# A change to a kernel

A Trainium2 kernel in raw Bass. Each change is traced through the code before it is run; then its result is given, and at the end why.

## The inputs

From the reference program:

~~~python
D_MODEL = 1024
BATCH = 1
SEQ = 512
DEPTH = 1
POOL_WIDTH = D_MODEL // 2
POOL_WINDOWS = (2, 4, 8, 16)
N_POOL_GROUPS = len(POOL_WINDOWS)
POOL_GROUP = POOL_WIDTH // N_POOL_GROUPS
HEAD_DIM = 64
N_HEADS = (D_MODEL // 2) // HEAD_DIM
N_KV = 2
HEADS_PER_KV = N_HEADS // N_KV
Q_WIDTH = N_HEADS * HEAD_DIM
KV_WIDTH = N_KV * HEAD_DIM
CMP_STRIDE = 16
CMP_BLOCK = 2 * CMP_STRIDE
CMP_HIDDEN = 4 * HEAD_DIM
SLC_BLOCK = 64
N_SELECT = 16
WINDOW = 512
Q_BLOCK = SLC_BLOCK
ALIBI_MAX = 8.0
MIX_SIZES = (POOL_WIDTH, Q_WIDTH, KV_WIDTH, KV_WIDTH, KV_WIDTH, KV_WIDTH, KV_WIDTH, KV_WIDTH, 3 * N_HEADS, 2 * D_MODEL)
MIX_IN = sum(MIX_SIZES)
V_SLOTS = (3, 5, 7)
D_FF = 2816
ALPHA = (2.0 * DEPTH) ** 0.25
BETA = (8.0 * DEPTH) ** -0.25
LN_EPS = 1e-5
NEG = -1e30
FORCE = 1e9
kernel_name = 'hybrid_pool_nsa_macaron_block'
~~~

The reference program's inputs, by name, type and shape:

~~~text
x: float32 [1, 512, 1024]
c: float32 [1, 1024]
ln_in_g: float32 [1024]
ln_in_b: float32 [1024]
w_ada: float32 [1, 1024, 9216]
b_ada: float32 [1, 9216]
ffn1_w_in: float32 [1, 1024, 5632]
ffn1_w_out: float32 [1, 2816, 1024]
ln1_g: float32 [1, 1024]
ln1_b: float32 [1, 1024]
w_mix_in: float32 [1, 1024, 3864]
pool_w: float32 [1, 4, 128, 128]
pool_scale: float32 [1, 512]
cmp_pos_k: float32 [1, 32, 64]
cmp_k_w1: float32 [1, 2048, 256]
cmp_k_w2: float32 [1, 256, 64]
cmp_pos_v: float32 [1, 32, 64]
cmp_v_w1: float32 [1, 2048, 256]
cmp_v_w2: float32 [1, 256, 64]
w_branch_a: float32 [1, 512, 1024]
w_branch_b: float32 [1, 512, 1024]
w_mix_out: float32 [1, 1024, 1024]
ln2_g: float32 [1, 1024]
ln2_b: float32 [1, 1024]
ffn2_w_in: float32 [1, 1024, 5632]
ffn2_w_out: float32 [1, 2816, 1024]
ln3_g: float32 [1, 1024]
ln3_b: float32 [1, 1024]
~~~

## The kernel

This version passes the check below. Parts that the changes do not touch are left out, as marked.

~~~python
import math
from contextlib import ExitStack
import numpy as np
import concourse.bass as bass
from concourse import mybir
F32 = mybir.dt.float32
F32R = mybir.dt.float32r
ALU = mybir.AluOpType
ACT = mybir.ActivationFunctionType
AX = mybir.AxisListType
P = 128
D = 1024
T = 512
KT = D // P
TT = T // P
F = 2816
FT = F // P
HEADS, HEAD = 8, 64
GROUPS = 2
HPG = HEADS // GROUPS
STRIDE = 16
N_CMP = T // STRIDE - 1
# ... lines 23 to 27 left out
NEG = -1e30
EPS = 1e-5
ALPHA = 2.0 ** 0.25
# ... lines 31 to 44 left out
C_BADA, C_LNG, C_LNB, C_PSCALE, C_C = 0, 72, 104, 136, 140
N_COLS = 148
LNS = 4
P_OFF = [0, 128, 384, 768]
P_LEN = 1280
# ... lines 50 to 56 stand in the diff
O_HHI = O_X + 4 * KT * T
O_HLO = O_HHI + 4 * KT * T
O_RAW = O_HLO + 4 * KT * T
# ... lines 60 to 62 left out
O_ACC = O_ADARAW + 3 * 2048
O_SCR = O_ACC + 3 * 4096
O_REGION = O_SCR + 4 * 2048
O_CONST = O_REGION + 2 * FT * 4 * T
# ... lines 67 to 73 stand in the diff
            return nc.alloc_sbuf_tensor_at(name, shape, dt, offset=offset)
        ctx.enter_context(nc.sbuf_tensor("whole", [P, 53200], F32))
        X = at("X", [P, KT, T], O_X)
        h_hi = at("h_hi", [P, KT, T], O_HHI, F32R)
        h_lo = at("h_lo", [P, KT, T], O_HLO, F32R)
# ... lines 79 to 81 left out
        ada_raw = at("ada_raw", [P, 3, 512], O_ADARAW)
        acc = at("acc", [P, 3, 1024], O_ACC)
        scr = at("scr", [P, 4, T], O_SCR)
# ... lines 85 to 91 stand in the diff
        V = at("V", [P, 2, TT, P], R + 12288)
        vT = at("vT", [P, 2, T], R + 16384)
        w1v = at("w1v", [P, PAIRS, 256], R)
# ... lines 95 to 119 left out
        ident = at("ident", [P, P], o)
        ones = at("ones", [P, P], o + 512)
        VC = at("VC", [P, P], o + 1024)
        colv = at("colv", [P, N_COLS], o + 1536)
        ada = at("ada", [P, 72], o + 2144)
        mod = at("mod", [P, 6, 8], o + 2432)
        cact = at("cact", [P, 8], o + 2624)
# ... lines 127 to 131 left out
        colp = at("colp", [P, 24], o + 4480)
        assert o + 4576 <= 229344
        psum = ctx.enter_context(nc.psum_tensor("psum", [P, 8, T], F32))
        def bank(n, w=T):
            return psum[:, n, 0:w]
        def sem(name):
            return ctx.enter_context(nc.semaphore(name))
        raw_landed = [sem(f"raw_landed{i}") for i in range(2)]
        ada_landed = [sem(f"ada_landed{i}") for i in range(3)]
        ada0_landed = [sem(f"ada0_landed{i}") for i in range(KT)]
# ... lines 142 to 147 left out
        split_done = sem("split_done")
        panels_used = sem("panels_used")
# ... lines 150 to 152 left out
        ada_acc_start = sem("ada_acc_start")
        ada_cols = sem("ada_cols")
        ada_taken = sem("ada_taken")
# ... lines 156 to 158 left out
        q_added = sem("q_added")
        sq_done = sem("sq_done")
        stats_ready = sem("stats_ready")
# ... lines 162 to 168 stand in the diff
        std_done = sem("std_done")
        mod_ready = sem("mod_ready")
        scaled = sem("scaled")
        xhat_done = sem("xhat_done")
        h_made = sem("h_made")
        h_hi_done = sem("h_hi_done")
        h_split = sem("h_split")
        x_scaled = sem("x_scaled")
        z_done = sem("z_done")
        tanh_done = sem("tanh_done")
        gated = sem("gated")
        hidden_made = sem("hidden_made")
        act_hi_done = sem("act_hi_done")
        act_split = sem("act_split")
        kv_blocks = sem("kv_blocks")
        act_evac = sem("act_evac")
# ... lines 185 to 225 left out
        N_ADA = {1: 6, "mix": 6, 2: 2}
# ... lines 227 to 236 left out
        def _(sp):
            def panel(p, src, width=1024, slot=None):
                need(sp, split_done, p - 1)
                sp.dma_start(raw[:, slot, 0:width], src).then_inc(raw_landed[slot], 16)
            def ada_unit(phase, step, q):
                u = ADA_BASE[phase] + N_ADA[phase] * step + q
                need(sp, ada_used, u - (2 if N_ADA[phase] == 6 else 1))
                col = (ADA_CHUNK[phase] + q // 2) * 1024 + (q % 2) * 512
                sp.dma_start(ada_raw[:, q % 3, :], ada_w[step, :, col:col + 512]).then_inc(
# ... lines 246 to 264 stand in the diff
                    step(it, False)
                ob = base + IN_PANELS
                with sp.Fori(0, 2) as it:
                    for m4 in range(4):
                        off = 0
                        for j, kn in enumerate(OUT_SPLIT):
                            i = 3 * m4 + j
                            panel(ob + 12 * it + i,
                                  ffn_out[n - 1, 4 * it + m4, :, off * P:(off + kn) * P],
                                  width=kn * P, slot=i % 2)
                            off += kn
# ... lines 276 to 285 stand in the diff
                p = B_MIX + i
                if name == "poolw":
                    panel(p, pool_w[:, :], width=512, slot=p % 2)
                else:
                    panel(p, mix_w[k8, :, :], slot=p % 2)
# ... lines 291 to 298 left out
            for i in range(3 * KT):
                branch_panel(i + 2)
                for q in range(2 * (i % 3), 2 * (i % 3) + 2):
                    ada_unit("mix", i // 3, q)
            for m in range(KT):
# ... lines 304 to 311 stand in the diff
        def _(gp):
            gp.memset(ones[:, :], 1.0).then_inc(memset_done, 1)
            def split(p, slot):
                gp.wait_ge(split_hi, p + 1)
                gp.tensor_tensor(w_lo[:, slot, :], raw[:, slot % 2, :], w_hi[:, slot, :].bitcast(F32),
                                 ALU.subtract).then_inc(split_done, 1)
            def splits(start, end):
# ... lines 319 to 321 left out
                with gp.Fori(head, tail) as it:
                    for slot in range(4):
                        split(4 * it + slot, slot)
                for p in range(4 * tail, end):
# ... lines 326 to 342 stand in the diff
                ws = slice(kk * P, (kk + 1) * P)
                pe.matmul(o_, w_hi[:, wslot, ws], xh, start=first, stop=False)
                pe.matmul(o_, w_hi[:, wslot, ws], xl, start=False, stop=False)
                return pe.matmul(o_, w_lo[:, wslot, ws], xh, start=False, stop=last)
            def panel_over_h(p, wslot, b, h_wait=None):
                pe.wait_ge(split_done, p + 1)
                for k in range(KT):
                    if h_wait is not None:
# ... lines 351 to 364 stand in the diff
                    for t in range(TT):
                        ins = pe.transpose(psum[:, 6 + i, t * P:(t + 1) * P],
                                           scr[:, i, t * P:(t + 1) * P], ident[:, :])
                    ins.then_inc(stats_ready, 1)
                for i in range(2):
                    pe.wait_ge(rows_made, 2 * L + i + 1)
# ... lines 371 to 403 stand in the diff
                                k += 1
                            ins.then_inc(panels_used, 1)
                out_tiles(0)
                out_tiles(1)
                pe.wait_ge(ada_taken, ada0 + N_ADA[n] // 2)
                norm_stats(1 if n == 1 else 3)
# ... lines 410 to 426 stand in the diff
                n = MIX8.index(name)
                b = n % 2
                if n in (2, 3):
                    pe.wait_ge(kv_blocks, 4 * (n - 1))
                if n > 3:
                    pe.wait_ge(act_evac, n - 3)
                p = pidx[name]
                panel_over_h(p, p % 4, b, h_wait)
# ... lines 435 to 464 left out
            pe.wait_ge(act_evac, MIX8.index("gate") - 1)
# ... lines 466 to 471 left out
            pe.wait_ge(act_evac, MIX8.index("q3") - 1)
# ... lines 473 to 561 left out
            for m in range(KT):
# ... lines 563 to 574 left out
                pe.wait_ge(split_done, p + 1)
# ... lines 576 to 579 left out
                for k in range(4):
                    ins = product(bank(b + 3), p % 4, 4 + k, o_hi[:, k, :], o_lo[:, k, :], k == 0, k == 3)
                ins.then_inc(panels_used, 1)
            pe.wait_ge(br_mixed, KT)
            pe.wait_ge(ada_used, ADA_BASE["mix"] + 8 * N_ADA["mix"])
# ... lines 585 to 591 stand in the diff
                for k in range(KT):
                    if m == 0:
                        pe.wait_ge(br_split, k + 1)
# ... lines 595 to 601 stand in the diff
        def _(act):
            chain = [0]
            def link(ins):
                chain[0] += 1
                ins.then_inc(act_chain, 1)
                act.wait_ge(act_chain, chain[0])
            def split(p, slot, filled):
                act.wait_ge(raw_landed[slot % 2], 16 * filled)
                need(act, panels_used, p - 3)
                act.activation(w_hi[:, slot, :], raw[:, slot % 2, :], ACT.Copy).then_inc(split_hi, 1)
            todo = [0]
            def split_before(used):
                while todo[0] < min(used + 3, N_PANELS):
                    p = todo[0]
                    split(p, p % 4, p // 2 + 1)
                    todo[0] += 1
            def wait_used(used):
                split_before(used)
                act.wait_ge(panels_used, used)
            def square(L, m):
# ... lines 622 to 624 left out
                else:
                    act.wait_ge(z_done, 8 * (L - 1) + m + 1)
                if m >= 2:
                    act.wait_ge(q_added, 7 * L + max(m - 2, 1))
                act.activation(scr[:, 2 + m % 2, :], X[:, m, :], ACT.Square).then_inc(sq_done, 1)
# ... lines 630 to 671 stand in the diff
                act.wait_ge(hidden_made, cb + FT)
                act.activation(act_hi[:, FT - 1, :], scr[:, (FT - 1) % 2, :], ACT.Copy).then_inc(act_hi_done, 1)
            act.dma_start(colv[:, :], cols[:, :]).then_inc(cols_landed, 16)
            act.dma_start(ident[:, :], ident_in[:, :]).then_inc(const_landed, 16)
# ... lines 676 to 679 left out
            act.activation(cact[:, :], colv[:, C_C:C_C + 8], ACT.Tanh, scale=0.5).then_inc(c_tanh, 1)
# ... lines 681 to 689 left out
            act.wait_ge(panels_used, B_MIX)
# ... lines 691 to 696 left out
            def taken(name):
                return B_MIX + MIX.index(name) + 1
            def k8_bank(name):
                return MIX8.index(name) % 2
            for g in range(4):
                wait_used(taken(f"u{g}"))
# ... lines 703 to 706 left out
                act.activation(pads[:, g % 2, 16:528], bank(k8_bank(f"u{g}")), ACT.Copy).then_inc(act_evac, 1)
                if g >= 1:
                    act.wait_ge(pool_delta, g + 1)
                    act.activation(pool_hi[:, g - 1, :], pads[:, 2 + (g - 1) % 2, 16:528],
# ... lines 711 to 724 stand in the diff
                wait_used(taken(f"q{j}"))
                act.activation(qT[:, j, :], bank(k8_bank(f"q{j}")), ACT.Copy, scale=HEAD ** -0.5).then_inc(act_evac, 1)
            act.wait_ge(cmp_shifted, 1)
            act.activation(Pc[:, :, :, 0:N_CMP], Pc[:, :, :, 0:N_CMP], ACT.Exp).then_inc(cmp_exp, 1)
            for br, name in enumerate(("kslc", "kwin")):
                wait_used(taken(name))
                act.activation(kT[:, br, :], bank(k8_bank(name)), ACT.Copy).then_inc(act_evac, 1)
            for g in range(4):
                act.wait_ge(pool_mixed, g + 1) if g < 3 else wait_used(taken("poolw"))
                act.activation(pool_hi[:, g, :], bank(4 + g % 2), ACT.Copy,
                               scale=colv[:, C_PSCALE + g:C_PSCALE + g + 1]).then_inc(poolout_hi, 1)
            for v, name in enumerate(("vslc", "vwin")):
                wait_used(taken(name))
                act.activation(vT[:, v, :], bank(k8_bank(name)), ACT.Copy).then_inc(act_evac, 1)
# ... lines 739 to 745 left out
            def take_turned(u):
                if u >= 2:
                    act.wait_ge(o_made, u - 1)
                for gi in (0, 2):
# ... lines 750 to 752 left out
                    act.activation(PT[:, u % 2, off:off + w], bank(PT_BANK[gi], w), ACT.Copy).then_inc(turned_act, 1)
            def take_head(h):
                j, g = h % HPG, h // HPG
                act.wait_ge(o_made, 2 * h + 2)
                act.activation(o_hi[64 * g:64 * g + 64, j, :], psum[64 * g:64 * g + 64, 6 + h % 2, :],
                               ACT.Copy).then_inc(o_hi_done, 1)
# ... lines 759 to 766 left out
            for m in range(KT):
                b = 4 * (m % 2)
                for q in range(2):
# ... lines 770 to 772 left out
                    act.activation(tab[:, m % 2, q, :], bank(b + q), ACT.Tanh, scale=0.5).then_inc(br_tanh, 1)
                act.wait_ge(br_mixed, m + 1)
                act.activation(mixed_hi[:, m, :], tab[:, m % 2, 0, :], ACT.Copy).then_inc(br_hi, 1)
# ... lines 776 to 787 left out
        def _(dve):
            chain = [0]
            def link(ins):
                chain[0] += 1
                ins.then_inc(dve_chain, 1)
                dve.wait_ge(dve_chain, chain[0])
# ... lines 794 to 806 left out
            def squares(L, m):
# ... lines 808 to 813 left out
                dve.tensor_tensor(scr[:, 1, :], a, scr[:, 2 + m % 2, :], ALU.add).then_inc(q_added, 1)
            def modulation(b, chunk):
# ... lines 816 to 819 left out
                dve.tensor_tensor(ada[:, 8 * chunk:8 * chunk + 8], colp[:, 0:8],
                                  colv[:, C_BADA + 8 * chunk:C_BADA + 8 * chunk + 8],
                                  ALU.add).then_inc(ada_taken, 1)
            def norm_columns(L):
                g = colv[:, C_LNG + 8 * L:C_LNG + 8 * L + 8]
                b = colv[:, C_LNB + 8 * L:C_LNB + 8 * L + 8]
                if L < 3:
                    sh = ada[:, 24 * L:24 * L + 8]
                    sc = ada[:, 24 * L + 8:24 * L + 16]
                    link(dve.tensor_scalar(mod[:, 5, :], sc, 1.0, None, ALU.add))
                    dve.tensor_tensor(mod[:, 0, :], mod[:, 5, :], g, ALU.mult)
                    link(dve.tensor_tensor(mod[:, 1, :], mod[:, 5, :], b, ALU.mult))
                    dve.tensor_scalar(mod[:, 2, :], g, ALPHA, None, ALU.mult)
                    dve.tensor_scalar(mod[:, 3, :], b, ALPHA, None, ALU.mult)
                    dve.tensor_tensor(mod[:, 1, :], mod[:, 1, :], sh, ALU.add).then_inc(mod_ready, 1)
                else:
                    dve.tensor_scalar(mod[:, 2, :], g, 1.0, None, ALU.mult)
                    dve.tensor_scalar(mod[:, 3, :], b, 1.0, None, ALU.mult).then_inc(mod_ready, 1)
            def norm(L):
# ... lines 839 to 848 left out
                dve.tensor_scalar(st[:, 3, :], st[:, 3, :], 0.0, EPS, ALU.max, ALU.add).then_inc(var_done, 1)
# ... lines 850 to 856 left out
                for i, row in enumerate((5, 7)):
                    if i:
                        dve.wait_ge(stats_small, L + 1)
                    dve.tensor_tensor(scr[:, i, :].rearrange("p (t c) -> p t c", c=P),
                                      ident[:, :].rearrange("p (o c) -> p o c", o=1).broadcast_to([P, TT, P]),
# ... lines 862 to 876 stand in the diff
                dve.wait_ge(ada_landed[q % 3], 16 * ada_slot_count(phase, step, q))
                a = acc[:, q // 2, (q % 2) * 512:(q % 2) * 512 + 512]
                if isinstance(step, int):
                    sc = cact[:, step:step + 1]
                else:
                    sc = cact[:, bass.ds(step, 1)]
                if isinstance(step, int) and step == 0:
                    dve.tensor_scalar(a, ada_raw[:, q % 3, :], sc, None, ALU.mult).then_inc(ada_used, 1)
                else:
                    dve.wait_ge(ada_used, u - N_ADA[phase] + 1)
                    dve.scalar_tensor_tensor(a, ada_raw[:, q % 3, :], sc, a, ALU.mult, ALU.add).then_inc(ada_used, 1)
            def feed_forward(n):
                base, cb = in_base(n), chunk_base(n)
                def lo(c, b):
                    dve.wait_ge(act_hi_done, cb + c + 1)
                    if isinstance(c, int):
                        hi, lo_ = act_hi[:, c, :], act_lo[:, c, :]
                    else:
# ... lines 895 to 917 stand in the diff
                    chunk(it, 0, False)
                    chunk(it, 1, False)
# ... lines 920 to 926 stand in the diff
                        modulation(6, gate_chunk + m)
                    if m == 0:
                        dve.wait_ge(ada_taken, cols0 + 1)
                        link(dve.tensor_scalar(mod[:, 4, :], ada[:, 8 * gate_chunk:8 * gate_chunk + 8], factor,
                                               None, ALU.mult))
                    if m == 3:
                        dve.wait_ge(ada_taken, cols0 + chunks)
                        dve.wait_ge(x_scaled, 8 * L)
                        norm_columns(L)
                    dve.wait_ge(panels_used, used(m))
                    dve.wait_ge(x_scaled, 8 * (L - 1) + m + 1)
                    dve.scalar_tensor_tensor(X[:, m, :], bank(4 + m % 2), mod[:, 4, m:m + 1], X[:, m, :],
                                             ALU.mult, ALU.add).then_inc(z_done, 1)
                    if m >= 1:
                        squares(L, m - 1)
                    sums(L, m)
                squares(L, KT - 1)
# ... lines 944 to 975 stand in the diff
            norm(1)
            norm_tiles(1)
            def taken(name):
                return B_MIX + MIX.index(name) + 1
            dve.wait_ge(h_split, 16)
# ... lines 981 to 984 left out
            for kv, name in enumerate(("kc", "vc")):
                dve.wait_ge(panels_used, taken(name))
# ... lines 987 to 996 left out
            for g, w in enumerate(WINDOWS):
                dve.wait_ge(act_evac, g + 1)
# ... lines 999 to 1003 left out
                step = 2
# ... lines 1005 to 1014 left out
                dve.tensor_tensor(s[:, 16:32], head, u[:, 16:32], ALU.subtract).then_inc(pool_delta, 1)
                if g >= 1:
                    dve.wait_ge(pool_hi_done, g)
                    dve.tensor_tensor(pool_lo[:, g - 1, :], pads[:, 2 + (g - 1) % 2, 16:528],
                                      pool_hi[:, g - 1, :].bitcast(F32), ALU.subtract).then_inc(pool_split, 1)
            dve.wait_ge(pool_hi_done, 4)
            dve.tensor_tensor(pool_lo[:, 3, :], pads[:, 3, 16:528],
                              pool_hi[:, 3, :].bitcast(F32), ALU.subtract).then_inc(pool_split, 1)
# ... lines 1023 to 1029 left out
            dve.scalar_tensor_tensor(scr[0:CROWS, 0, :], sq, 1.0, hb, ALU.add, ALU.mult).then_inc(cmp_act, 1)
# ... lines 1031 to 1134 left out
            for m in range(KT):
# ... lines 1136 to 1139 left out
                for q in range(2):
                    dve.wait_ge(br_tanh, 2 * m + q + 1)
                    dve.scalar_tensor_tensor(tab[:, m % 2, q, :], tab[:, m % 2, q, :], 1.0, bank(b + 2 + q),
                                             ALU.add, ALU.mult).then_inc(br_gated, 1)
                dve.wait_ge(br_gated, 2 * m + 2)
                dve.tensor_tensor(tab[:, m % 2, 0, :], tab[:, m % 2, 0, :], tab[:, m % 2, 1, :],
                                  ALU.add).then_inc(br_mixed, 1)
# ... lines 1147 to 1155 left out
def _tiles(w):
    K, N = w.shape
    return np.ascontiguousarray(w.reshape(K // P, P, N // P, P).transpose(2, 1, 0, 3)).reshape(N // P, P, K)
def _constants():
# ... lines 1160 to 1163 left out
    end = np.arange(N_CMP) * STRIDE + 2 * STRIDE - 1
    d = t[:, None] - end[None, :]
    slopes = 2.0 ** -np.arange(1.0, HEADS + 1)
    cb = np.where(d[:, None, :] < 0, NEG, -slopes[None, :, None] * d[:, None, :]).astype(np.float32)
    cb = cb.reshape(TT, P, HEADS, N_CMP).transpose(1, 0, 2, 3)
# ... lines 1169 to 1174 left out
def _mixer_columns():
    q0, kv0, g0 = 512, 1024, 1792
    br0 = g0 + 24
    at = {f"u{g}": np.arange(P) + P * g for g in range(4)}
# ... lines 1179 to 1181 left out
        at[n] = np.arange(P) + kv0 + P * i
# ... lines 1183 to 1187 left out
def kernel(**inputs):
# ... lines 1189 to 1193 left out
    arrays = {}
    arrays["xT"] = np.ascontiguousarray(a["x"][0].T.reshape(KT, P, T).transpose(1, 0, 2))
    arrays["cols"] = np.ascontiguousarray(np.concatenate(
        [column(a["b_ada"][0])] + [column(v) for v in (a["ln_in_g"], a["ln1_g"][0], a["ln2_g"][0], a["ln3_g"][0],
# ... lines 1198 to 1205 stand in the diff
    padded = np.concatenate([a["w_mix_in"][0], np.zeros((D, 1), np.float32)], axis=1)
    arrays["mix_w"] = _tiles(padded[:, cols])
    arrays["pool_w"] = np.ascontiguousarray(a["pool_w"][0].transpose(1, 0, 2)).reshape(P, 4 * P)
    heads = np.concatenate([np.concatenate([np.arange(64) + 64 * j, np.arange(64) + 64 * (4 + j)]) for j in range(4)])
    arrays["branch_w"] = np.concatenate([_tiles(a["w_branch_a"][0]), _tiles(a["w_branch_b"][0][heads])], axis=2)
    arrays["mixout_w"] = _tiles(a["w_mix_out"][0])
    arrays["w1"] = np.stack([a[n][0].reshape(PAIRS, P, 256).transpose(1, 0, 2) for n in ("cmp_k_w1", "cmp_v_w1")])
    arrays["w2"] = np.ascontiguousarray(
        np.stack([a[n][0].reshape(HID_T, P, HEAD) for n in ("cmp_k_w2", "cmp_v_w2")]).transpose(2, 0, 1, 3))
    arrays["pos"] = np.ascontiguousarray(
        np.stack([a[n][0].reshape(PAIRS, P).T for n in ("cmp_pos_k", "cmp_pos_v")], axis=1))
    arrays.update(_constants())
    nc = _bacc.Bacc("TRN2", target_bir_lowering=False, num_devices=1)
    ins = {}
    for name in arrays:
# ... lines 1221 to 1227 stand in the diff
    return np.ascontiguousarray(got.reshape(D, T).T).reshape(1, T, D)
~~~

## The check

Each version is built for the chip and then run in the instruction-level simulator with its race detector on. The run must end, and the outputs must be finite and agree with the reference within bounds. A version can fail by a data race, a semaphore race, a deadlock, NaN or inf, wrong values, a read of memory that it has not written, or a refusal by the build. The simulator fills memory that was never written with NaN and refuses most reads of bytes that still belong to an earlier tile.

## Change 1, to the kernel above

~~~diff
--- before.py
+++ after.py
@@ -50,7 +50,10 @@
 PT_OFF = [0, 512, 896, 1152]
 PT_GROUPS = [[0], [1], [2, 3]]
 PT_BANK = [4, 5, 0]
-ADA_DIRECT = 3
+FIRST = 6
+FIRST_PANELS = [[0, 1], [], [2], [], [3], [4], [5], [6]]
+POOL_NORM = 5
+LAST_ORDER = [0, 1, 5, 2, 3, 6, 4, 7]
 UNITS = [(h, br) for h in range(HEADS) for br in range(2)]
 SBUF_BASE = 16512
 O_X = SBUF_BASE
@@ -67,7 +70,7 @@
 def need(eng, sem, value):
     if not isinstance(value, int) or value > 0:
         eng.wait_ge(sem, value)
-def build(nc, xT, cols, ada_w, ffn_in, ffn_out, mix_w, pool_w, branch_w, mixout_w,
+def build(nc, xT, cols, ada_w, ada1, ffn_in, ffn_out, mix_w, pool_w, branch_w, mixout_w,
           w1, w2, pos, ident_in, dist_in, cbias_in, cmask_in, icnt_in, out):
     with ExitStack() as ctx:
         def at(name, shape, offset, dt=F32):
@@ -85,7 +88,8 @@
         hbuf = at("hbuf", [P, KT, T], O_REGION + 20480)
         act_hi = at("act_hi", [P, FT, T], O_REGION, F32R)
         act_lo = at("act_lo", [P, FT, T], O_REGION + FT * 2048, F32R)
-        ada_start = at("ada_start", [P, KT, 2048], O_REGION)
+        ada_first = [at(f"ada_first{k}", [P, KT, 2 * P], O_REGION + (8192 * k if k < 2 else 20480 + 8192 * k))
+                     for k in range(KT)]
         R = O_REGION
         qT = at("qT", [P, 4, T], R)
         kT = at("kT", [P, 2, T], R + 8192)
@@ -162,7 +166,14 @@
         stats_small = sem("stats_small")
         rows_made = sem("rows_made")
         rows_ready = sem("rows_ready")
-        ada_direct = sem("ada_direct")
+        rows_copied = sem("rows_copied")
+        first_step = sem("first_step")
+        first_acc = sem("first_acc")
+        first_cols = sem("first_cols")
+        first_summed = sem("first_summed")
+        first_mod = sem("first_mod")
+        xhat_pool = sem("xhat_pool")
+        pool_scaled = sem("pool_scaled")
         cmp_turned = sem("cmp_turned")
         cmp_hidden_T = sem("cmp_hidden_T")
         var_done = sem("var_done")
@@ -246,19 +257,20 @@
                     ada_landed[q % 3], 16)
             def feed_forward(n):
                 base = in_base(n)
-                def step(it, with_ada, with_panels=True):
+                def step(it, with_ada, started=0):
                     for j in range(4):
                         c = 2 * it + 2 + j // 2
-                        if with_panels:
+                        if j >= started:
                             panel(base + 4 * it + 4 + j, ffn_in[n - 1, c, j % 2, :, :], slot=j % 2)
                         if with_ada:
                             per = N_ADA[n]
                             for q in ([0, 1], [2], [3, 4], [5])[j]:
                                 if q < per:
                                     ada_unit(n, it, q)
-                for j in range(2 if n == 1 else 0, 4):
-                    panel(base + j, ffn_in[n - 1, j // 2, j % 2, :, :], slot=j % 2)
-                step(0, True)
+                if n == 2:
+                    for j in range(4):
+                        panel(base + j, ffn_in[n - 1, j // 2, j % 2, :, :], slot=j % 2)
+                step(0, True, 3 if n == 1 else 0)
                 with sp.Fori(1, KT) as it:
                     step(it, True)
                 with sp.Fori(KT, FT // 2 - 1) as it:
@@ -276,10 +288,10 @@
             for i in range(4):
                 sp.dma_start(X[:, 2 * i:2 * i + 2, :], xT[:, 2 * i:2 * i + 2, :]).then_inc(
                     x_landed[i], 16)
-            for j in range(2):
-                panel(j, ffn_in[0, 0, j, :, :], slot=j)
             for k in range(KT):
-                sp.dma_start(ada_start[:, k, :], ada_w[k, :, 0:2048]).then_inc(ada0_landed[k], 16)
+                for p in FIRST_PANELS[k]:
+                    panel(p, ffn_in[0, p // 2, p % 2, :, :], slot=p % 2)
+                sp.dma_start(ada_first[k][:, :, :], ada1[k, :, :, :]).then_inc(ada0_landed[k], 16)
             feed_forward(1)
             k8 = 0
             for i, name in enumerate(MIX):
@@ -304,8 +316,8 @@
                 p = B_MIXOUT + m
                 panel(p, mixout_w[m, :, :], slot=p % 2)
             feed_forward(2)
-            for m in range(KT):
-                sp.wait_ge(x_scaled, 8 * 3 + m + 1)
+            for i, m in enumerate(LAST_ORDER):
+                sp.wait_ge(x_scaled, 8 * 3 + i + 1)
                 sp.dma_start(out[m, :, :], X[:, m, :]).then_inc(out_stored, 16)
             sp.wait_ge(out_stored, 16 * KT)
         @block.gpsimd
@@ -326,17 +338,24 @@
                     split(p, p % 4)
             start = 0
             for L, end in enumerate((B_FFN1, B_MIX, B_FFN2)):
-                if end:
+                if L:
                     splits(start, end + 3)
-                else:
-                    for p in range(3):
-                        split(p, p)
-                start = end + 3
+                start = end + 3 if L else FIRST + 1
                 for m in range(KT):
+                    if L == 0:
+                        for p in FIRST_PANELS[m]:
+                            split(p, p % 4)
                     gp.wait_ge(h_hi_done, 8 * L + m + 1)
                     gp.tensor_tensor(h_lo[:, m, :], hbuf[:, m, :], h_hi[:, m, :].bitcast(F32),
                                      ALU.subtract).then_inc(h_split, 1)
             splits(start, N_PANELS)
+            gp.wait_ge(z_done, 8 * 3)
+            for m in range(POOL_NORM, KT):
+                gp.wait_ge(rows_copied, 2 * 1 + 1)
+                gp.tensor_tensor(X[:, m, :], X[:, m, :], scr[:, 2, :], ALU.mult).then_inc(pool_scaled, 1)
+                gp.wait_ge(rows_copied, 2 * 1 + 2)
+                gp.wait_ge(pool_scaled, m - POOL_NORM + 1)
+                gp.tensor_tensor(X[:, m, :], X[:, m, :], scr[:, 3, :], ALU.subtract).then_inc(xhat_pool, 1)
         @block.tensor
         def _(pe):
             def product(o_, wslot, kk, xh, xl, first, last):
@@ -351,14 +370,22 @@
                         pe.wait_ge(h_split, h_wait + k + 1)
                     ins = product(bank(b), wslot, k, h_hi[:, k, :], h_lo[:, k, :], k == 0, k == KT - 1)
                 ins.then_inc(panels_used, 1)
-            def turn_modulation(s, b, count, taken=None):
-                if taken is not None:
-                    pe.wait_ge(ada_taken, taken)
+            def turn_modulation(s, b, taken):
+                need(pe, ada_taken, taken)
                 for m in range(8):
                     ins = pe.transpose(psum[:, b + m // 4, (m % 4) * P:(m % 4) * P + P],
                                        acc[:, s, m * P:(m + 1) * P], ident[:, :])
-                if count:
-                    ins.then_inc(ada_cols, 1)
+                ins.then_inc(ada_cols, 1)
+            def turn_first(k):
+                pe.wait_ge(first_acc, 2 * (k + 1))
+                if k == 0:
+                    pe.wait_ge(rows_copied, 2)
+                if k >= 2:
+                    pe.wait_ge(first_summed, k - 1)
+                for q in range(4):
+                    ins = pe.transpose(psum[:, 6 + k % 2, q * P:(q + 1) * P],
+                                       acc[:, k % 2, q * P:(q + 1) * P], ident[:, :])
+                ins.then_inc(first_cols, 1)
             def norm_stats(L):
                 for i, added in enumerate((s_added, q_added)):
                     pe.wait_ge(added, 7 * (L + 1))
@@ -371,33 +398,46 @@
                     pe.matmul(bank(6 + i), ones[:, :], scr[:, i, :], start=True, stop=True).then_inc(rows_ready, 1)
             def feed_forward(n):
                 base, cb = in_base(n), chunk_base(n)
-                def chunk(it, c2, first=False):
+                def chunk(it, c2, b):
                     c = 2 * it + c2
-                    need(pe, hidden_made, cb + c - 1)
+                    need(pe, hidden_made, cb + c - 1 if b == 2 * c2 else 0)
                     for gu in range(2):
-                        panel_over_h(base + 2 * c + gu, 2 * c2 + gu, 2 * c2 + gu,
-                                     (0 if n == 1 else 16) if first and gu == 0 else None)
-                chunk(0, 0, True)
-                chunk(0, 1)
-                with pe.Fori(1, FT // 2) as it:
-                    chunk(it, 0)
-                    chunk(it, 1)
+                        panel_over_h(base + 2 * c + gu, 2 * c2 + gu, b + gu)
+                h0 = 0 if n == 1 else 16
+                if n == 1:
+                    turn_first(0)
+                for i in range(FIRST * KT):
+                    k, m = divmod(i, FIRST)
+                    if m == 0:
+                        if n == 1 and k + 1 < KT:
+                            turn_first(k + 1)
+                        pe.wait_ge(h_split, h0 + k + 1)
+                    if i % 8 == 0:
+                        pe.wait_ge(split_done, base + i // 8 + 1)
+                    ins = product(bank(m), (i // 8) % 4, i % 8, h_hi[:, k, :], h_lo[:, k, :], k == 0, k == KT - 1)
+                    if i % 8 == 7:
+                        ins.then_inc(panels_used, 1)
+                chunk(1, 1, 6)
+                with pe.Fori(2, FT // 2) as it:
+                    chunk(it, 0, 0)
+                    chunk(it, 1, 2)
                 ob = base + IN_PANELS
                 pe.wait_ge(ada_used, ADA_BASE[n] + 8 * N_ADA[n])
-                pe.wait_ge(act_split, cb + FT)
                 zb = 0 if n == 1 else 16
-                ada0 = 1 if n == 1 else 7
+                ada0 = 0 if n == 1 else 6
                 def out_tiles(it):
                     for m4 in range(4):
                         m = 4 * it + m4
                         if it == 0 and m4 < N_ADA[n] // 2:
-                            turn_modulation(m4, 6, True, ada0 + m4)
+                            turn_modulation(m4, 6, ada0 + m4)
                         if not isinstance(it, int) or m >= 2:
                             pe.wait_ge(z_done, zb + m - 1)
                         k = 0
                         for j, kn in enumerate(OUT_SPLIT):
                             i = 3 * m4 + j
                             pe.wait_ge(split_done, ob + 12 * it + i + 1)
+                            if it == 0 and m4 == 0:
+                                pe.wait_ge(act_split, cb + k + kn)
                             for kk in range(kn):
                                 ins = product(bank(4 + m4 % 2), i % 4, kk, act_hi[:, k, :],
                                               act_lo[:, k, :], k == 0, k == FT - 1)
@@ -410,17 +450,6 @@
             pe.wait_ge(memset_done, 1)
             pe.wait_ge(const_landed, 16 * 4)
             norm_stats(0)
-            for k in range(ADA_DIRECT):
-                pe.wait_ge(ada0_landed[k], 16)
-            pe.wait_ge(ada_acc_start, 1)
-            for c in range(16):
-                for k in range(ADA_DIRECT):
-                    ins = pe.matmul(psum[:, 5, c:c + 1], ada_start[:, k, c * P:(c + 1) * P], cact[:, k:k + 1],
-                                    start=(k == 0), stop=(k == ADA_DIRECT - 1))
-            ins.then_inc(ada_direct, 1)
-            pe.wait_ge(ada_acc_start, KT - ADA_DIRECT + 1)
-            turn_modulation(0, 0, False)
-            turn_modulation(1, 2, True)
             feed_forward(1)
             pidx = {name: B_MIX + i for i, name in enumerate(MIX)}
             def k8_panel(name, h_wait=None):
@@ -585,7 +614,7 @@
             for m in range(KT):
                 p = B_MIXOUT + m
                 if m < 3:
-                    turn_modulation(m, 6, True, 4 + m)
+                    turn_modulation(m, 6, 3 + m)
                 if m >= 2:
                     pe.wait_ge(z_done, 8 + m - 1)
                 pe.wait_ge(split_done, p + 1)
@@ -595,7 +624,7 @@
                     ins = product(bank(4 + m % 2), p % 4, k, mixed_hi[:, k, :], mixed_lo[:, k, :],
                                   k == 0, k == KT - 1)
                 ins.then_inc(panels_used, 1)
-            pe.wait_ge(ada_taken, 7)
+            pe.wait_ge(ada_taken, 6)
             norm_stats(2)
             feed_forward(2)
         @block.scalar
@@ -630,42 +659,66 @@
             def norm(L):
                 act.wait_ge(var_done, L + 1)
                 act.activation(st[:, 4, :], st[:, 3, :], ACT.Sqrt).then_inc(std_done, 1)
-                if L == 0:
-                    split_before(0)
-                act.wait_ge(mod_ready, L + 1)
+                if L in (0, 3):
+                    for i in range(2):
+                        act.wait_ge(rows_ready, 2 * L + i + 1)
+                        act.activation(scr[:, 2 + i, :], bank(6 + i), ACT.Copy).then_inc(rows_copied, 1)
+                if L:
+                    act.wait_ge(mod_ready, L + 1)
                 if L < 3:
                     def make_h(m):
                         act.wait_ge(xhat_done, 8 * L + m + 1)
+                        if L == 0:
+                            act.wait_ge(first_mod, m + 1)
                         act.activation(hbuf[:, m, :], X[:, m, :], ACT.Identity,
                                        bias=mod[:, 1, m:m + 1], scale=mod[:, 0, m:m + 1]).then_inc(h_made, 1)
-                    make_h(0)
+                    if L:
+                        make_h(0)
                     for m in range(KT):
-                        if m + 1 < KT:
+                        if L == 0:
+                            for p in FIRST_PANELS[m]:
+                                split(p, p % 4, p // 2 + 1)
+                                todo[0] += 1
+                            make_h(m)
+                        elif m + 1 < KT:
                             make_h(m + 1)
                         act.wait_ge(h_made, 8 * L + m + 1)
                         act.activation(h_hi[:, m, :], hbuf[:, m, :], ACT.Copy).then_inc(h_hi_done, 1)
-                for m in range(KT):
-                    act.wait_ge(xhat_done, 8 * L + m + 1)
+                if L == 0:
+                    act.wait_ge(mod_ready, 1)
+                for m in range(KT) if L < 3 else LAST_ORDER:
+                    if L == 3 and m >= POOL_NORM:
+                        act.wait_ge(xhat_pool, m - POOL_NORM + 1)
+                    else:
+                        act.wait_ge(xhat_done, 8 * L + m + 1)
                     act.activation(X[:, m, :], X[:, m, :], ACT.Identity,
                                    bias=mod[:, 3, m:m + 1], scale=mod[:, 2, m:m + 1]).then_inc(x_scaled, 1)
             def feed_forward(n):
                 base, cb = in_base(n), chunk_base(n)
-                def chunk(it, c2):
+                def chunk(it, c2, b=None):
                     c = 2 * it + c2
                     if not (isinstance(c, int) and c == 0):
                         act.wait_ge(hidden_made, cb + c)
                         act.activation(act_hi[:, c - 1, :] if isinstance(c, int) else
                                        act_hi[:, bass.ds(c - 1, 1), :].rearrange("p o t -> p (o t)"),
                                        scr[:, 1 - c2, :], ACT.Copy).then_inc(act_hi_done, 1)
-                    split(base + 2 * c + 3, (2 * c2 + 3) % 4, base // 2 + c + 2)
-                    act.wait_ge(panels_used, base + 2 * c + 1)
+                    if b is None:
+                        split(base + 2 * c + 3, (2 * c2 + 3) % 4, base // 2 + c + 2)
+                        act.wait_ge(panels_used, base + 2 * c + 1)
                     need(act, act_split, cb + c - 1)
-                    act.activation(scr[:, c2, :], bank(2 * c2), ACT.Tanh, scale=0.5).then_inc(tanh_done, 1)
-                    split(base + 2 * c + 4, 2 * c2, base // 2 + c + 3)
-                assert todo[0] == base + 3
-                chunk(0, 0)
-                chunk(0, 1)
-                with act.Fori(1, FT // 2) as it:
+                    act.activation(scr[:, c2, :], bank(2 * c2 if b is None else b), ACT.Tanh,
+                                   scale=0.5).then_inc(tanh_done, 1)
+                    if b is None:
+                        split(base + 2 * c + 4, 2 * c2, base // 2 + c + 3)
+                wait_used(base + FIRST)
+                for c in range(FIRST // 2):
+                    chunk(c // 2, c % 2, 2 * c)
+                p = base + 9
+                split(p, p % 4, p // 2 + 1)
+                act.wait_ge(panels_used, base + 7)
+                chunk(1, 1, 6)
+                split(p + 1, (p + 1) % 4, (p + 1) // 2 + 1)
+                with act.Fori(2, FT // 2) as it:
                     chunk(it, 0)
                     chunk(it, 1)
                 todo[0] = base + IN_PANELS + 3
@@ -711,14 +764,14 @@
                                    ACT.Copy).then_inc(pool_hi_done, 1)
             act.wait_ge(pool_delta, 5)
             act.activation(pool_hi[:, 3, :], pads[:, 3, 16:528], ACT.Copy).then_inc(pool_hi_done, 1)
-            wait_used(taken("gate"))
-            act.activation(vT[:, 0, :], bank(k8_bank("gate")), ACT.Tanh, scale=0.5).then_inc(act_evac, 1)
             act.wait_ge(cmp_hidden, 1)
             hb = psum[0:CROWS, 2, :]
             sq = scr[0:CROWS, 1, :]
             act.activation(sq, hb, ACT.Square).then_inc(cmp_sq, 1)
             act.wait_ge(cmp_arg, 1)
             act.activation(sq, sq, ACT.Tanh, scale=GELU_A).then_inc(cmp_tanh, 1)
+            wait_used(taken("gate"))
+            act.activation(vT[:, 0, :], bank(k8_bank("gate")), ACT.Tanh, scale=0.5).then_inc(act_evac, 1)
             wait_used(taken("q0"))
             act.activation(qT[:, 0, :], bank(k8_bank("q0")), ACT.Copy, scale=HEAD ** -0.5).then_inc(act_evac, 1)
             for j in range(1, 4):
@@ -862,15 +915,23 @@
                                       st[:, row, :].rearrange("p (t o) -> p t o", o=1).broadcast_to([P, TT, P]),
                                       ALU.mult).then_inc(rows_made, 1)
             def normalize_tile(L, m):
-                if m < KT:
-                    dve.wait_ge(rows_ready, 2 * L + 1)
-                    dve.tensor_tensor(X[:, m, :], X[:, m, :], bank(6), ALU.mult).then_inc(scaled, 1)
+                if m < (POOL_NORM if L == 3 else KT):
+                    if L:
+                        dve.wait_ge(rows_ready, 2 * L + 1)
+                    else:
+                        dve.wait_ge(rows_copied, 1)
+                    dve.tensor_tensor(X[:, m, :], X[:, m, :], bank(6) if L else scr[:, 2, :],
+                                      ALU.mult).then_inc(scaled, 1)
                 if m >= 1:
-                    dve.wait_ge(rows_ready, 2 * L + 2)
+                    if L:
+                        dve.wait_ge(rows_ready, 2 * L + 2)
+                    else:
+                        dve.wait_ge(rows_copied, 2)
                     dve.wait_ge(scaled, 8 * L + m)
-                    dve.tensor_tensor(X[:, m - 1, :], X[:, m - 1, :], bank(7), ALU.subtract).then_inc(xhat_done, 1)
+                    dve.tensor_tensor(X[:, m - 1, :], X[:, m - 1, :], bank(7) if L else scr[:, 3, :],
+                                      ALU.subtract).then_inc(xhat_done, 1)
             def norm_tiles(L):
-                for m in range(KT + 1):
+                for m in range((POOL_NORM if L == 3 else KT) + 1):
                     normalize_tile(L, m)
             def ada_unit(phase, step, q):
                 u = ADA_BASE[phase] + N_ADA[phase] * step + q
@@ -895,23 +956,26 @@
                         hi = act_hi[:, bass.ds(c, 1), :].rearrange("p o t -> p (o t)")
                         lo_ = act_lo[:, bass.ds(c, 1), :].rearrange("p o t -> p (o t)")
                     dve.tensor_tensor(lo_, scr[:, b, :], hi.bitcast(F32), ALU.subtract).then_inc(act_split, 1)
-                def chunk(it, c2, with_ada):
+                def chunk(it, c2, with_ada, b=None):
                     c = 2 * it + c2
                     if not (isinstance(c, int) and c == 0):
                         lo(c - 1, 1 - c2)
                     dve.wait_ge(tanh_done, cb + c + 1)
-                    dve.scalar_tensor_tensor(scr[:, c2, :], scr[:, c2, :], 1.0, bank(2 * c2),
+                    b0 = 2 * c2 if b is None else b
+                    dve.scalar_tensor_tensor(scr[:, c2, :], scr[:, c2, :], 1.0, bank(b0),
                                              ALU.add, ALU.mult).then_inc(gated, 1)
                     if with_ada:
                         per = N_ADA[n] // 2
                         for q in range(per * c2, per * c2 + per):
                             ada_unit(n, it, q)
                     dve.wait_ge(gated, cb + c + 1)
-                    dve.wait_ge(panels_used, base + 2 * c + 2)
-                    dve.tensor_tensor(scr[:, c2, :], scr[:, c2, :], bank(2 * c2 + 1), ALU.mult).then_inc(hidden_made, 1)
-                chunk(0, 0, True)
-                chunk(0, 1, True)
-                with dve.Fori(1, KT) as it:
+                    dve.wait_ge(panels_used, base + (FIRST if b is not None and b < FIRST else 2 * c + 2))
+                    dve.tensor_tensor(scr[:, c2, :], scr[:, c2, :], bank(b0 + 1), ALU.mult).then_inc(hidden_made, 1)
+                for q in range(N_ADA[n]):
+                    ada_unit(n, 0, q)
+                for c in range(4):
+                    chunk(c // 2, c % 2, c >= 2, 2 * c)
+                with dve.Fori(2, KT) as it:
                     chunk(it, 0, True)
                     chunk(it, 1, True)
                 with dve.Fori(KT, FT // 2) as it:
@@ -920,7 +984,7 @@
                 lo(FT - 1, (FT - 1) % 2)
             def residual(L, gate_chunk, factor, used):
                 chunks = 1 if L == 3 else 3
-                cols0 = {1: 1, 2: 4, 3: 7}[L]
+                cols0 = {1: 0, 2: 3, 3: 6}[L]
                 for m in range(KT):
                     if m < chunks:
                         dve.wait_ge(ada_cols, cols0 + m + 1)
@@ -944,32 +1008,45 @@
             dve.wait_ge(c_tanh, 1)
             link(dve.scalar_tensor_tensor(cact[:, :], cact[:, :], 1.0, colv[:, C_C:C_C + 8], ALU.add, ALU.mult))
             dve.tensor_scalar(cact[:, :], cact[:, :], 0.5, None, ALU.mult).then_inc(ada_acc_start, 1)
-            a01 = acc[:, 0:2, :].rearrange("p s c -> p (s c)")
             for m in range(KT):
                 sums(0, m)
                 if m >= 1:
                     squares(0, m)
+            g0, b0 = colv[:, C_LNG:C_LNG + 8], colv[:, C_LNB:C_LNB + 8]
+            dve.tensor_scalar(mod[:, 2, :], g0, ALPHA, None, ALU.mult)
+            dve.tensor_scalar(mod[:, 3, :], b0, ALPHA, None, ALU.mult).then_inc(mod_ready, 1)
+            def first_sums(k):
+                dve.wait_ge(ada0_landed[k], 16)
+                if k >= 2:
+                    dve.wait_ge(first_cols, k - 1)
+                for r in range(KT):
+                    a = acc[:, k % 2, (r % 2) * 2 * P:(r % 2) * 2 * P + 2 * P]
+                    w = ada_first[k][:, r, :]
+                    if r < 2:
+                        ins = dve.tensor_scalar(a, w, cact[:, r:r + 1], None, ALU.mult)
+                    else:
+                        dve.wait_ge(first_step, (KT - 2) * k + r - 1)
+                        ins = dve.scalar_tensor_tensor(a, w, cact[:, r:r + 1], a, ALU.mult, ALU.add)
+                    ins.then_inc(first_step if r < KT - 2 else first_acc, 1)
+            def first_columns(k):
+                dve.wait_ge(first_cols, k + 1)
+                dve.tensor_reduce(colp[:, 0:2], bank(6 + k % 2).rearrange("p (a s c) -> p s a c", a=2, s=2),
+                                  AX.XY, ALU.add).then_inc(first_summed, 1)
+                dve.wait_ge(first_summed, k + 1)
+                link(dve.tensor_tensor(ada[:, k:16:8], colp[:, 0:2], colv[:, C_BADA + k:C_BADA + 16:8], ALU.add))
+                link(dve.tensor_scalar(mod[:, 5, k:k + 1], ada[:, 8 + k:9 + k], 1.0, None, ALU.add))
+                dve.tensor_tensor(mod[:, 0, k:k + 1], mod[:, 5, k:k + 1], g0[:, k:k + 1], ALU.mult)
+                dve.scalar_tensor_tensor(mod[:, 1, k:k + 1], b0[:, k:k + 1], mod[:, 5, k:k + 1], ada[:, k:k + 1],
+                                         ALU.mult, ALU.add).then_inc(first_mod, 1)
+            first_sums(0)
             norm(0)
+            first_sums(1)
+            normalize_tile(0, 0)
             for k in range(KT):
-                normalize_tile(0, k)
-                if k >= ADA_DIRECT:
-                    dve.wait_ge(ada0_landed[k], 16)
-                    dve.wait_ge(ada_acc_start, k - ADA_DIRECT + 1)
-                    if k == ADA_DIRECT:
-                        ins = dve.tensor_scalar(a01, ada_start[:, k, :], cact[:, k:k + 1], None, ALU.mult)
-                    else:
-                        ins = dve.scalar_tensor_tensor(a01, ada_start[:, k, :], cact[:, k:k + 1], a01,
-                                                       ALU.mult, ALU.add)
-                    ins.then_inc(ada_acc_start, 1)
-            normalize_tile(0, KT)
-            dve.wait_ge(ada_direct, 1)
-            link(dve.tensor_tensor(ada[:, 0:16], psum[:, 5, 0:16], colv[:, C_BADA:C_BADA + 16], ALU.add))
-            dve.wait_ge(ada_cols, 1)
-            link(dve.tensor_reduce(colp[:, 0:16], psum[:, 0:4, :].rearrange("p b (m c) -> p (b m) c", c=P),
-                                   AX.X, ALU.add))
-            dve.tensor_tensor(ada[:, 0:16], ada[:, 0:16], colp[:, 0:16], ALU.add).then_inc(ada_taken, 1)
-            dve.wait_ge(ada_taken, 1)
-            norm_columns(0)
+                normalize_tile(0, k + 1)
+                if k + 2 < KT:
+                    first_sums(k + 2)
+                first_columns(k)
             feed_forward(1)
             ob1 = B_FFN1 + IN_PANELS
             residual(1, 2, 0.25, lambda m: ob1 + 3 * m + 3)
@@ -1198,8 +1275,11 @@
                                                       a["ln_in_b"], a["ln1_b"][0], a["ln2_b"][0], a["ln3_b"][0])]
         + [column(a["pool_scale"][0]), column(a["c"][0])], axis=1))
     arrays["ada_w"] = np.ascontiguousarray(a["w_ada"][0]).reshape(KT, P, 9 * D)
+    arrays["ada1"] = a["w_ada"][0][:, :2 * D].reshape(KT, P, 2, KT, P).transpose(3, 1, 0, 2, 4).reshape(KT, P, KT, 2 * P)
     def ffn_in(w):
-        return np.stack([_tiles(w[:, :F]), _tiles(w[:, F:])], axis=1)
+        panels = np.stack([_tiles(w[:, :F]), _tiles(w[:, F:])], axis=1).reshape(2 * FT, P, KT, P)
+        first = panels[:FIRST].transpose(2, 0, 1, 3).reshape(FIRST, KT, P, P).transpose(0, 2, 1, 3)
+        return np.concatenate([first, panels[FIRST:]]).reshape(FT, 2, P, D)
     arrays["ffn_in"] = np.stack([ffn_in(a["ffn1_w_in"][0]), ffn_in(a["ffn2_w_in"][0])])
     arrays["ffn_out"] = np.stack([_tiles(a["ffn1_w_out"][0]), _tiles(a["ffn2_w_out"][0])])
     cols = _mixer_columns()
@@ -1221,7 +1301,7 @@
         arrays[name] = np.ascontiguousarray(arrays[name])
         ins[name] = nc.dram_tensor(f"in_{name}", arrays[name].shape, F32, kind="ExternalInput").ap()
     out = nc.dram_tensor("out_0", (KT, P, T), F32, kind="ExternalOutput").ap()
-    build(nc, *[ins[n] for n in ("xT", "cols", "ada_w", "ffn_in", "ffn_out", "mix_w", "pool_w", "branch_w",
+    build(nc, *[ins[n] for n in ("xT", "cols", "ada_w", "ada1", "ffn_in", "ffn_out", "mix_w", "pool_w", "branch_w",
                                  "mixout_w", "w1", "w2", "pos", "ident", "dist", "cbias", "cmask", "icnt")], out)
     r = _run(nc, [{f"in_{n}": v for n, v in arrays.items()}], core_ids=[0])
     got = r.results[0]["out_0"]
~~~

### Trace

1. The hunks, in the diff's order.
- Constants: `FIRST = 6`, `FIRST_PANELS`, `POOL_NORM = 5`, `LAST_ORDER`. `ada1` is a new DRAM input.
- `ada_first[k]` replaces `ada_start`. New semaphores are `rows_copied`, `first_*`, `xhat_pool`, `pool_scaled`.
- SP: panels 0 to 6 are interleaved with eight `ada_first` loads, `step(0, True, 3)` follows, and stores use `LAST_ORDER`.
- GpSimd: early splits per m, and a tail that normalizes X tiles 5 to 7.
- PE: `turn_first` on banks 6/7, the first six panels into banks 0 to 5, `chunk(1, 1, 6)`, act_split waits per out group, ada_taken bases down by one.
- ACT: row copies to scr 2/3 for L 0 and 3, a new panel schedule, and the gate evacuation moved after the cmp Tanh.
- DVE: `first_sums`, `first_columns`, step-0 ada units hoisted, new chunk banks. Host: packing of `ada1` and `ffn_in`.

2. Memory. Each `ada_first` holds 8*256*4 = 8192 bytes. k=0 is at 0, k=1 at 8192..16384, k=2 at 36864, k=7 at 77824..86016. hbuf is 20480..36864 and the region is 90112 bytes, so none overlap. act_hi and act_lo reuse these bytes only after hidden_made, which DVE raises after its last `ada_first` read.

3. Layouts. `ada1` becomes (k, p, r, s, c). acc block q is (r%2, s), and the reduce `"p (a s c) -> p s a c"` over XY leaves s, stored to columns k and k+8. With k=7 that is 7 and 15: shift and scale. `ffn_in` item i = 6k+m sits in panel i//8, block i%8, which is exactly what PE reads with `divmod(i, FIRST)`. Values agree.

4. `first_sums` counters. first_step rises 6 per k. At r=2 the wait is 6k+1 (r=0 finished), at r=7 it is 6k+6 (r=5 finished). first_acc reaches 2(k+1). For k>=2 the wait `first_cols, k - 1` covers the transpose of k-2. Is cact fresh, now that the ada_acc_start wait is gone? `sums` and `squares` run between; their waits are in omitted lines, while the printed chain on scr is an accumulate. norm_columns already relies on a later DVE increment covering mod 0, so nothing printed shows a stale read.

5. Banks 6 and 7 at L=0. PE writes bank 6 after `rows_copied, 2`; turn k>=2 waits first_summed k-1, the reduce of k-2. DVE normalizes from scr 2/3. `chunk(1, 1, 6)` takes `need(..., 0)`, with no wait of its own. Could reduces 6 and 7 still be reading? h_split 8 needs h_made 8, hence first_mod 8, after reduce 7. PE waited for it at k=7. For n=2, h_split 24 likewise follows the last bank 7 read.

6. Startup cycle, by hand. SP k=2 needs split_done 1, given by GpSimd's split at m=0, which waits for ACT's. k=5 (panel 4) needs 3: panel 2 is split at ACT m=2, which needs first_mod 2, which needs ada_first[3], already issued. k=6 needs 4: panel 3 at m=4, needing first_mod 4 and load 5. k=7 needs 5: panel 4 at m=5, needing first_mod 5 and load 6. ACT's split 4 needs panels_used 1 (i=7, k=1), split 5 needs 2 (k=2), split 6 needs 3 (i=23, k=3). PE at k needs panel (6k+5)//8 = 0,1,2,2,3,4,5,5, each split by that m. It moves.

7. After startup todo is 7; `wait_used(base + FIRST)` splits 7 and 8. SP issues 7 after ada units 0 to 4, whose waits need DVE's hoisted units only. Panel 9 needs split_done 8. Unit 9 needs ada_used 7, given by DVE chunk 2. Unit 11 sits behind panel 11, needing split_done 10, and ACT splits 9 before the tanh of chunk 3. PE chunk 4 on banks 0/1 waits hidden_made 3; chunk 5 waits 4; chunk 21 waits 20. Panel 11 filled count is base//2+6, right. For n=2 todo starts at base+3 and the loop splits through base+8. No cycle.

8. Out tiles. turn_modulation now precedes the act_split wait; bank 6 was last read by chunk 3, covered by hidden_made cb+20. Per group waits rise to cb+22. ACT has already split ob to ob+2. ada_cols and ada_taken bases 0, 3, 6 fit three, three and one modulations.

9. Gate move. ACT now waits cmp_hidden before evacuating gate. q1 on PE (index 8) waits act_evac 5, which is the gate. If cmp_hidden came after q1 this would deadlock. PE lines 435 to 464 are left out, so this stays undecided. Three panels beyond u3 are already split, so hidden work placed before q1 can proceed.

10. Tail. z_done 24 = 3*8. rows_copied 3 and 4 follow 2 from L=0. GpSimd reads X and scr only, legal since it cannot touch PSUM. pool_scaled waits 1, 2, 3; xhat_pool gates ACT tiles 5, 6, 7. DVE handles 0 to 4, scaled 24+m. Stores wait 24+i+1 in ACT's order.

11. Is bank 6 shared at L=3? ACT copies `bank(6 + i)` after rows_ready 7, and DVE multiplies by `bank(6)` after the same value. Nothing orders the two reads. The Trainium skill's PSUM page says ScalarE against VectorE reads of one bank and quadrant also collide on the chip. No bytes are written, so values in a simulator are unchanged; whether its detector reports read against read is not settled by the printed lines.

12. Weighing. Indices, counts, banks and startup waits close. Two places remain: the read pair of step 11 and the hidden position of cmp_hidden. The riskiest new write is PE's `chunk(1, 1, 6)` into banks 6/7, closed by `pe.wait_ge(h_split, h0 + k + 1)`. The forecast is a pass, with a bank conflict at L=3 as the main alternative.

Verdict before the run: it passes the check (chance of passing: 62 in 100).

### Result

The version failed with a data race.

~~~text
PsumBankConflict: PSUM bank conflict (core 0): Activation READ(psum) and the earlier DVE READ(psum) both use PSUM bank 6, partitions 0-31, and nothing orders them: the earlier instruction is DVE instruction #951 and engine Activation is only synchronized with DVE instructions through #948.
Prior Instruction I-7773 : DVE TensorTensor wait:S[rows_ready]>=7 out=[dt.float32@X_49_set+512:[[4096, 128], [1, 512]]] in=[dt.float32@X_49_set+512:[[4096, 128], [1, 512]], dt.float32@psum_set+3072:[[4096, 128], [1, 512]]] op=AluOpType.mult  update:S[scaled]++1
Current Instruction I-5916 : ACT Activation wait:S[rows_ready]>=7 out=[dt.float32@scr_57_set+1024:[[2048, 128], [1, 512]]] in=[dt.float32@psum_set+3072:[[4096, 128], [1, 512]], 0, 1, 0] func=ActivationFunctionType.Copy  update:S[rows_copied]++1
~~~

## Trying a fix

Step 11 found it: I-7773, DVE's multiply by `bank(6)`, and I-5916, ACT's copy to `scr` slot 2, both wait only for `rows_ready` 7. The subtract by `bank(7)` has the same slip. DVE should read the copies.

~~~diff
--- before.py
+++ after.py
@@ -917,17 +917,17 @@
             def normalize_tile(L, m):
                 if m < (POOL_NORM if L == 3 else KT):
-                    if L:
+                    if L in (1, 2):
                         dve.wait_ge(rows_ready, 2 * L + 1)
                     else:
-                        dve.wait_ge(rows_copied, 1)
-                    dve.tensor_tensor(X[:, m, :], X[:, m, :], bank(6) if L else scr[:, 2, :],
+                        dve.wait_ge(rows_copied, 2 * (L // 3) + 1)
+                    dve.tensor_tensor(X[:, m, :], X[:, m, :], bank(6) if L in (1, 2) else scr[:, 2, :],
                                       ALU.mult).then_inc(scaled, 1)
                 if m >= 1:
-                    if L:
+                    if L in (1, 2):
                         dve.wait_ge(rows_ready, 2 * L + 2)
                     else:
-                        dve.wait_ge(rows_copied, 2)
+                        dve.wait_ge(rows_copied, 2 * (L // 3) + 2)
                     dve.wait_ge(scaled, 8 * L + m)
-                    dve.tensor_tensor(X[:, m - 1, :], X[:, m - 1, :], bank(7) if L else scr[:, 3, :],
+                    dve.tensor_tensor(X[:, m - 1, :], X[:, m - 1, :], bank(7) if L in (1, 2) else scr[:, 3, :],
                                       ALU.subtract).then_inc(xhat_done, 1)
             def norm_tiles(L):
~~~

At L=3 only ACT now reads the row results in banks 6 and 7; DVE waits for `rows_copied` 3 and 4 and takes the same values from `scr` slots 2 and 3, as GpSimd does. ACT's copies wait on nothing that DVE's normalization produces, so no cycle arises, and no later printed write touches those slots. The remaining risk is a fault in the tail, such as GpSimd's tiles, that the first message hid. Chance of passing: 88 in 100.

The patched version passed the check.

The pass confirms the cause: with DVE reading the copies at L=3, the conflict is gone and no second fault shows. It was not run on a chip. The patch cures the fault, because `normalize_tile` no longer reads banks 6 and 7 there. DVE's tiles now wait for ACT's copies, so the overlap of the two reads is given up; GpSimd's tiles stay. The bank 7 hunk was not tested alone.

## Why change 1 failed

The deciding rule is on the Trainium skill's PSUM page: two engines on one bank and quadrant must be ordered, reads against reads included. Before the change ACT made no copy of these banks in `norm`, so `normalize_tile` had no second reader to meet. On a chip, overlapping ScalarE and VectorE reads raise `PSUM_COLLISION` and mostly return wrong data, so harm is possible whenever the reads overlap.

The trace in hindsight. Step 11 found the exact pair and wrote "Nothing orders the two reads", then left it open: "whether its detector reports read against read is not settled by the printed lines". The page it cited counts reads against reads as collisions, and the check runs with a race detector, so step 11 supported a forecast of failure. Its remark that values in a simulator are unchanged set aside that a race alone fails the check. Step 12 then weighed the pair as an alternative to a pass instead of ranking it first.

The printed code already showed the contrast: L=0 uses `rows_copied` and `scr`, and L=3 uses `rows_ready` and `bank(6) if L`. Step 10 counted DVE's tiles 0 to 4 without naming the bank they read.

Step 9's deadlock question about `cmp_hidden` did not come about: the patched version keeps the gate move and ends. The counts in steps 4, 6 and 7 hold.

To carry over. When a change makes a second engine access a PSUM bank and quadrant that another engine also uses, check for each phase that one access waits for the other. Where both only read, the second engine may instead wait for a copy in SBUF and read that. A shared wait on the PE producer does not order the two readers, and reads of one bank and quadrant by two engines collide when they overlap in time.
